# A change to a kernel

A Trainium2 kernel in Tile for eight cores. Each change is traced through the code before it is run; then its result is given, and at the end why.

## The inputs

From the reference program:

~~~python
D_MODEL = 1024
BATCH = 1
SEQ = 256
DEPTH = 4
CHUNK = 64
N_MIXERS = 3
N_RET = (DEPTH + 2) // 3
N_CONV = (DEPTH + 1) // 3
N_SB = DEPTH // 3
RET_HEADS = 4
RET_DK = D_MODEL // RET_HEADS
RET_DV = 2 * D_MODEL // RET_HEADS
ROPE_BASE = 10000.0
CONV_WIDTH = 31
SB_HEADS = 16
SB_DH = D_MODEL // SB_HEADS
SB_BLOCK = 128
D_FF = 4 * D_MODEL
EPS = 1e-6
kernel_name = "hybrid_ret_conv_stickbreak_trunk"
_drawn_inputs = setup_float32
def setup_float32(seed: int = 0) -> dict:
    key = jax.random.key(0)
    ks = iter(jax.random.split(key, 32))
    f32 = jnp.float32
    def nrm(shape, scale):
        return jax.random.normal(next(ks), shape, f32) * scale
    def gain(shape):
        return 1.0 + 0.02 * jax.random.normal(next(ks), shape, f32)
    D = D_MODEL
    return {
        "x": jax.random.normal(next(ks), (BATCH, SEQ, D), f32),
        "norm_mix": gain((DEPTH, D)),
        "norm_ffn": gain((DEPTH, D)),
        "ret_w_in": nrm((N_RET, D, 6 * D), D ** -0.5),
        "ret_q_norm": gain((N_RET, RET_DK)),
        "ret_k_norm": gain((N_RET, RET_DK)),
        "ret_gn_w": gain((N_RET, 2 * D)),
        "ret_gn_b": nrm((N_RET, 2 * D), 0.01),
        "ret_w_out": nrm((N_RET, 2 * D, D), (2 * D) ** -0.5),
        "conv_pw1_w": nrm((N_CONV, D, 2 * D), D ** -0.5),
        "conv_pw1_b": nrm((N_CONV, 2 * D), 0.01),
        "conv_dw_w": nrm((N_CONV, CONV_WIDTH, D), CONV_WIDTH ** -0.5),
        "conv_dw_b": nrm((N_CONV, D), 0.01),
        "conv_ln_w": gain((N_CONV, D)),
        "conv_ln_b": nrm((N_CONV, D), 0.01),
        "conv_pw2_w": nrm((N_CONV, D, D), D ** -0.5),
        "conv_pw2_b": nrm((N_CONV, D), 0.01),
        "sb_w_in": nrm((N_SB, D, 3 * D), D ** -0.5),
        "sb_q_norm": gain((N_SB, SB_DH)),
        "sb_k_norm": gain((N_SB, SB_DH)),
        "sb_w_out": nrm((N_SB, D, D), D ** -0.5),
        "ffn_w1": nrm((DEPTH, D, D_FF), D ** -0.5),
        "ffn_w2": nrm((DEPTH, D_FF, D), D_FF ** -0.5),
        "final_norm": gain((D,)),
    }
def setup_float32(seed=0):
    import zlib
    import numpy as np
    out = dict(_drawn_inputs(seed))
    spreads = {}
    factors = {'ret_q_norm': 3.941,
     'ret_k_norm': 3.81,
     'ret_gn_w': 3.886,
     'ret_gn_b': 7.832,
     'conv_pw1_b': 8.0,
     'conv_dw_b': 5.859,
     'conv_ln_w': 5.426,
     'conv_ln_b': 8.0,
     'conv_pw2_b': 7.444,
     'sb_q_norm': 28.374,
     'sb_k_norm': 27.884,
     'final_norm': 8.431}
    for name, (base, spread) in spreads.items():
        noise = np.random.default_rng([zlib.crc32(name.encode()), seed]).standard_normal(out[name].shape)
        drawn = base * np.exp(spread * noise) if base else spread * noise
        out[name] = __import__('jax').numpy.asarray(drawn.astype(out[name].dtype))
    for name, factor in factors.items():
        out[name] = (out[name] * factor).astype(out[name].dtype)
    return out
def setup_inputs():
    return {k: jnp.asarray(v).astype(jnp.bfloat16) for k, v in setup_float32(0).items()}
~~~

## The kernel

This version passes the check below. Parts that the changes do not touch are left out, as marked.

~~~python
import numpy as np
import ml_dtypes
from concourse import mybir
import concourse.bass as bass
AX = ("core_a", "core_b", "hbm")
AF = mybir.ActivationFunctionType
ALU = mybir.AluOpType
F32 = mybir.dt.float32
F16 = mybir.dt.float16
BF = mybir.dt.bfloat16
EPS = 1e-6
T = 128
ALLCORES = [list(range(8))]
def input_shard_spec():
    return {
        "norm_ffn": (None, AX),
        "final_norm": (AX,),
        "ret_gn_w": (None, AX),
        "ret_gn_b": (None, AX),
        "ret_w_out": (None, AX, None),
        "conv_dw_w": (None, None, AX),
        "conv_dw_b": (None, AX),
# ... lines 23 to 30 left out
def _consts():
# ... lines 32 to 37 left out
    cb = np.concatenate([i128, neg, blk], 1).astype(ml_dtypes.bfloat16)
# ... lines 39 to 44 left out
    for r in range(8):
        lg = np.log(1.0 - 2.0 ** (-5.0 - (r // 2)))
        D = np.exp(lg * np.abs(idx[:, None] - idx[None, :])) * ((idx[:, None] // 64) <= (idx[None, :] // 64)) / 16.0
# ... lines 48 to 50 left out
def kernel(tc, ins, outs):
    nc = tc.nc
    out = outs[0]
    V, S, G, PE = nc.vector, nc.scalar, nc.gpsimd, nc.tensor
    S.preload_act_table_set("natural_log_exp_and_others")
    cb_np, ch_np, dec_np, idf_np = _consts()
    cb_d = nc.inline_tensor(cb_np, "c_bf")
    ch_d = nc.inline_tensor(ch_np, "c_fh")
    dec_d = nc.inline_tensor(dec_np, "c_dec")
    idf_d = nc.inline_tensor(idf_np, "c_idf")
    pid = nc.partition_id()
    head = pid // 2
    from contextlib import ExitStack
    with ExitStack() as es:
        wp = es.enter_context(tc.sbuf_pool(name="wp", bufs=1))
        cp = es.enter_context(tc.sbuf_pool(name="cp", bufs=1))
        xp = es.enter_context(tc.sbuf_pool(name="xp", bufs=1))
        tp = es.enter_context(tc.sbuf_pool(name="tp", bufs=2))
        pp = es.enter_context(tc.psum_pool(name="pp", bufs=1))
        def ps_mm(name):
            return pp.tile([128, 512], F32, name=name, tag="mm", bufs=5)
        def ps_sm(name):
            return pp.tile([128, 512], F32, name=name, tag="sm", bufs=3)
        def tmp(shape, dt, name, tag, bufs=2):
            return tp.tile(shape, dt, name=name, tag=tag, bufs=bufs)
        x_d = ins["x"]
        paced = []
        def dma(o, i, pace=0):
            d = nc.sync.dma_start(out=o, in_=i)
            if pace and len(paced) >= pace:
                tc.add_manual_dep(
                    d.ins,
                    paced[-pace].ins.name,
                    mybir.DependencyInfo(mybir.DependencyClass.Sync, mybir.DependencyReason.DATA),
                    reason="bound the loads in flight",
                )
            paced.append(d)
            return d
        def wload(shape, src, name, tag=None, bufs=1, pieces=1, pace=0):
            t = wp.tile(shape, BF, name=name, tag=tag or name, bufs=bufs)
            k = shape[1]
            for p in range(pieces):
                a, b = p * k // pieces, (p + 1) * k // pieces
                dma(t[:, a:b, :], src[:, a:b, :], pace)
            return t
        def kp(ap):
            return ap.rearrange("(k p) n -> p k n", p=128)
        W = {}
        def ld_ret(j, n, pace=0):
            wi = ins["ret_w_in"]
            if n == "o":
                src = kp(ins["ret_w_out"][j])
                W["o", j] = wload([128, 2, 1024], src, f"wo{j}", "wo", pieces=2, pace=pace)
                return
            if n == "v":
                t = wp.tile([128, 8, 512], BF, name=f"wv{j}", tag="wv", bufs=1)
                for h, off in enumerate((pid * 256 + 2048, head * 1024 + 2304 - pid * 256)):
                    for a in (0, 4):
                        dma(t[:, a : a + 4, h * 256 : h * 256 + 256], kp(wi[j, :, bass.ds(off, 256)])[:, a : a + 4, :], pace)
                W["v", j] = t
                return
            off = {"q": head * 256, "k": head * 256 + 1024, "g": pid * 256 + 4096}[n]
            W[n, j] = wload([128, 8, 256], kp(wi[j, :, bass.ds(off, 256)]), f"w{n}{j}", f"w{n}", pieces=2, pace=pace)
        def load_ffn(l, pace):
            W["1", l] = wload([128, 8, 512], kp(ins["ffn_w1"][l]), f"w1_{l}", "w1", bufs=3, pieces=8, pace=pace)
            W["2", l] = wload([128, 4, 1024], kp(ins["ffn_w2"][l]), f"w2_{l}", "w2", bufs=2, pieces=4, pace=pace)
        xin = [cp.tile([128, 1024], BF, name=f"xin{s}") for s in range(2)]
        cb = cp.tile([128, 384], BF, name="cb")
        ch = cp.tile([128, 640], F16, name="ch")
        vec_a = cp.tile([12, 128], BF, name="vec_a")
        xs_in = cp.tile([128, 2, 128], BF, name="xs_in")
        dec = cp.tile([128, 256], F32, name="dec")
        idf = cp.tile([128, 128], F32, name="idf")
        vec = cp.tile([24, 128], BF, name="vec")
        vec2 = cp.tile([40, 128], BF, name="vec2")
        dma(xin[0][:], x_d[0, 0:128, :])
        dma(cb[:], cb_d[:, :])
        dma(vec_a[0:8, :], ins["norm_mix"][0].rearrange("(a b) -> a b", b=128))
        dma(vec_a[8:10, :], ins["ret_q_norm"][0].rearrange("(a b) -> a b", b=128))
        dma(vec_a[10:12, :], ins["ret_k_norm"][0].rearrange("(a b) -> a b", b=128))
        dma(idf[:], idf_d[:, :])
        dma(ch[:], ch_d[:, :])
        dma(xin[1][:], x_d[0, 128:256, :])
        ld_ret(0, "k")
        ld_ret(0, "q")
        rows = [
            (0, 31, ins["conv_dw_w"][0]),
            (31, 32, ins["conv_pw1_b"][:, bass.ds(pid * 128, 128)]),
            (32, 33, ins["conv_pw1_b"][:, bass.ds(pid * 128 + 1024, 128)]),
            (33, 34, ins["conv_dw_b"][:, :]),
            (34, 35, ins["conv_ln_w"][:, :]),
            (35, 36, ins["conv_ln_b"][:, :]),
            (36, 37, ins["conv_pw2_b"][:, :]),
        ]
        for a, b, src in rows:
            dma(vec2[a:b, :], src)
        for i, nm in enumerate(("sb_q_norm", "sb_k_norm")):
            for hh in range(2):
                dma(vec2[37 + i : 38 + i, hh * 64 : hh * 64 + 64], ins[nm][:, :])
        ld_ret(0, "v")
        dma(dec[:], dec_d[bass.ds(pid * 128, 128), :])
        dma(xs_in[:], x_d[0, :, bass.ds(pid * 128, 128)].rearrange("(s p) c -> p s c", p=128))
        ld_ret(0, "g")
        for a, b, src in [
            (0, 4, ins["norm_mix"][:, bass.ds(pid * 128, 128)]),
            (4, 8, ins["norm_ffn"][:, :]),
            (8, 9, ins["final_norm"][:].rearrange("(a b) -> a b", a=1)),
            (9, 13, ins["ret_gn_w"][:, :].rearrange("j (a b) -> (j a) b", b=128)),
            (13, 17, ins["ret_gn_b"][:, :].rearrange("j (a b) -> (j a) b", b=128)),
            (17, 19, ins["ret_q_norm"][1].rearrange("(a b) -> a b", b=128)),
            (19, 21, ins["ret_k_norm"][1].rearrange("(a b) -> a b", b=128)),
        ]:
            dma(vec[a:b, :], src)
        ld_ret(0, "o")
        load_ffn(0, 3)
        wi = ins["conv_pw1_w"]
        W["cg"] = wload([128, 8, 128], kp(wi[0, :, bass.ds(pid * 128 + 1024, 128)]), "wcg", pieces=2, pace=3)
        W["ca"] = wload([128, 8, 128], kp(wi[0, :, bass.ds(pid * 128, 128)]), "wca", pieces=2, pace=3)
        W["c2"] = wload([128, 8, 128], kp(ins["conv_pw2_w"][0]), "wc2", pieces=2, pace=3)
        load_ffn(1, 3)
        wi = ins["sb_w_in"]
        for i, nm in enumerate("qkv"):
            W["s" + nm] = wload([128, 8, 128], kp(wi[0, :, bass.ds(pid * 128 + 1024 * i, 128)]), "ws" + nm, pieces=2, pace=3)
        W["so"] = wload([128, 1, 1024], kp(ins["sb_w_out"][0]), "wso", pace=3)
        load_ffn(2, 3)
        for n in "kqvgo":
            ld_ret(1, n, 3)
        load_ffn(3, 3)
        idb, neg, blk = cb[:, 0:128], cb[:, 128:256], cb[:, 256:384]
        idh = ch[:, 0:128]
        def const(shape, dt, val, name):
            t = cp.tile(shape, dt, name=name)
            G.memset(t[:], val)
            return t
        eps_t = const([128, 1], F32, EPS, "eps_t")
        one_t = const([128, 1], F32, 1.0, "one_t")
        o8 = const([8, 128], F32, 1.0 / 1024, "o8")
        onec = const([128, 1], BF, 1.0, "onec")
        onech = const([128, 1], F16, 1.0, "onech")
        c256 = const([128, 128], BF, 1.0 / 256, "c256")
        c512 = const([128, 128], BF, 1.0 / 512, "c512")
        k1024 = const([128, 128], F32, 1.0 / 1024, "k1024")
        ones_scan = const([128, 256], F32, 1.0, "ones_scan")
        hb = cp.tile([128, 30 + 256], F16, name="hb")
        G.memset(hb[:, 0:30], 0.0)
        def act(o, i, f, bias=0.0, scale=1.0):
            return S.activation(o, i, f, bias=bias, scale=scale)
        def bc2(ap, n):
            return ap.unsqueeze(1).to_broadcast([ap.shape[0], n, ap.shape[1]])
        vaT = cp.tile([128, 12], F32, name="vaT")
        pv = pp.tile([128, 12], BF, name="pv_a", tag="sm", bufs=3)
        PE.transpose(pv[:], vec_a[:], cb[0:12, 0:12])
        V.tensor_copy(vaT[:], pv[:])
        vT = cp.tile([128, 21], F32, name="vT")
        vT2 = cp.tile([128, 39], F32, name="vT2")
        def load_cols(dst, src, n, name):
            pv2 = pp.tile([128, n], BF, name=name, tag="sm", bufs=3)
            PE.transpose(pv2[:], src[0:n, :], cb[0:n, 0:n])
            V.tensor_copy(dst[:], pv2[:])
        def col(i):
            return vT[:, i : i + 1]
        def col2(i):
            return vT2[:, i : i + 1]
        def rot_tables(j):
            gq = [vaT[:, 8:9], vaT[:, 9:10]] if j == 0 else [col(17), col(18)]
            gk = [vaT[:, 10:11], vaT[:, 11:12]] if j == 0 else [col(19), col(20)]
            C = cp.tile([128, 4, 256], F16, name=f"rc{j}", tag="rc", bufs=1)
            Sn = cp.tile([128, 4, 256], F16, name=f"rs{j}", tag="rs", bufs=1)
            e = V
            for i, g in enumerate(gk + gq):
                e.tensor_scalar(C[:, i, :], ch[:, 128:384], g, None, ALU.mult)
                e.tensor_scalar(Sn[:, i, :], ch[:, 384:640], g, None, ALU.mult)
            return C, Sn
        every, part_r, ev = {}, {}, {}
        for s in range(2):
            eb_ = [xp.tile([128, 8, 128], F16, name=f"ev_{g}{s}") for g in range(2)]
            pb_ = [xp.tile([128, 8, 128], F16, name=f"pr_{g}{s}") for g in range(2)]
            sb_ = [xp.tile([8, 128], F32, name=f"st_{g}{s}") for g in range(2)]
# ... lines 229 to 231 left out
            every["c2", s] = xp.tile([128, 8, 128], F16, name=f"ev_c2{s}")
            for i, n in enumerate(["m0", "f0", "f1", "m2", "f2", "m3", "f3"]):
                part_r[n, s] = pb_[i % 2]
            ev["ln", s] = xp.tile([8, 256], F32, name=f"stl_{s}")
# ... lines 236 to 239 left out
        NL = 8
        pending = []
        def settle():
            slot, src = pending.pop(0)
            cc.wait_inc(cc.sems[n_sems + slot], G.remote_dma_broadcast_local_sem_inc, acquire_for_writing=[src[:]], block_collective=True)
        def bcast(dst, src, **kw):
            if len(pending) >= NL - 2:
                settle()
            i = n_sent[0]
            n_sent[0] += 1
            inc = cc.remote_dma_broadcast_einops(dst[:], src[:], remote_sem=cc.sems[i], local_sem=cc.sems[n_sems + i % NL], **kw)
            pending.append((i % NL, src))
            cc.wait_inc(cc.sems[i], inc, acquire=[dst[:]])
        def allgather(n, s, src):
            bcast(every[n, s], src, repeat="R p f -> S p R f")
            return every[n, s]
        def alltoall(n, s, src):
            bcast(part_r[n, s], src, rearrange="R p S f -> S p R f")
            return part_r[n, s]
        def rowgather(n, s, ps_row, m):
            st = tmp([1, m], F32, f"row_{n}{s}", f"row{m}", 3 if m == 128 else 2)
            act(st[:], ps_row, AF.Copy)
            bcast(ev[n, s], st, repeat="R p f -> S (R p) f")
            return ev[n, s]
        def rowbc(e, m, lhsT, name):
            p = ps_sm(name)
            PE.matmul(p[:, 0:m], lhsT, e[:], start=True, stop=True)
            return p
        def rsqrt(o, i, bias, scale, name):
            t = tmp(list(o.shape), F32, "ln_" + name, f"ln{o.shape[-1]}_{len(o.shape)}", 2)
            act(t[:], i, AF.Ln, bias=bias, scale=scale)
            act(o, t[:], AF.Exp, scale=-0.5)
        def sigmoid(x, shape, name):
            c = tmp(shape, F32, "sgc_" + name, f"sgc{len(shape)}", 2)
            act(c[:], x, AF.Exp, scale=-1.0)
            act(c[:], c[:], AF.Ln, bias=one_t[:])
            act(c[:], c[:], AF.Exp, scale=-1.0)
            return c
        X = [None, None]
        XP = [None, None]
        def set_pre(s, w, name, extra=None):
            xp_ = tmp([128, 128], F32, f"xpre_{name}{s}", f"xpre{s}", 2)
            if extra is None:
                V.tensor_scalar(xp_[:], X[s][:], w, None, ALU.mult)
            else:
                V.tensor_scalar(xp_[:], X[s][:], extra, w, ALU.add, ALU.mult)
            XP[s] = xp_
        def residual(s, ps_sum, w, name, bias=None):
            xw = tmp([128, 128], F16, f"xw_{name}{s}", f"xw{s}", 2)
            V.scalar_tensor_tensor(xw[:], ps_sum, w, XP[s][:], ALU.mult, ALU.add)
            e = allgather(name, s, xw)
            xn = tmp([128, 128], F32, f"x_{name}{s}", f"x{s}", 2)
            if bias is None:
                V.tensor_tensor(xn[:], ps_sum, X[s][:], ALU.add)
            else:
                V.scalar_tensor_tensor(xn[:], ps_sum, bias, X[s][:], ALU.add, ALU.add)
            X[s] = xn
            yield 0.5, 1.2
            sq = tmp([128, 128], BF, f"sq_{name}{s}", f"sq{s}", 2)
            act(sq[:], xn[:], AF.Square)
            pr = ps_sm(f"psq_{name}{s}")
            PE.matmul(pr[0:1, 0:128], onec[:], sq[:], start=True, stop=True)
            st = rowgather("x" + name, s, pr[0:1, 0:128], 128)
            HSTATE[s] = (e, st)
            yield 0.1, 0.9
        def norm_row(s, st, name, want_b=False, want_c=False):
            p = ps_sm(f"pms_{name}{s}")
            if isinstance(st, tuple):
                PE.matmul(p[:, 0:128], k1024[:], st[1][:], start=True, stop=True)
                c, c_scale = st[0][:], 1.0 / 1024
            else:
                PE.matmul(p[:, 0:128], o8[:], st[:], start=True, stop=True)
                if want_c:
                    PE.matmul(p[:, 128:129], st[:], o8[:, 0:1], start=True, stop=True)
                c, c_scale = p[:, 128:129], 1.0
            rb = tmp([128, 128], F32, f"rb_{name}{s}", f"rb{s}", 2)
            rsqrt(rb[:], p[:, 0:128], eps_t[:], 1.0, f"rb{name}{s}")
            eb = rc = vs = None
            if want_b:
                eb = tmp([128, 128], F32, f"eb_{name}{s}", f"eb{s}", 2)
                V.tensor_scalar(eb[:], p[:, 0:128], EPS, EPS, ALU.add, ALU.mult)
            if want_c:
                vs = tmp([128, 1], F32, f"vs_{name}{s}", f"vs{s}", 2)
                V.tensor_scalar(vs[:], c, c_scale, EPS, ALU.mult, ALU.add)
                rc = tmp([128, 1], F32, f"rc_{name}{s}", f"rcc{s}", 2)
                rsqrt(rc[:], vs[:], 0.0, 1.0, f"rc{name}{s}")
            return rb, eb, rc, vs
        def mm_k(po, lhs, rhs):
            n = len(lhs)
            for i in range(n):
                PE.matmul(po, lhs[i], rhs[i], start=(i == 0), stop=(i == n - 1))
        def sum_parts(pr, name):
            p = ps_sm(name)
            for r in range(8):
                PE.matmul(p[:, 0:128], idh, pr[:, r, :], start=(r == 0), stop=(r == 7))
            return p[:, 0:128]
        def out_proj(s, w, src_chunks, name, rows=None):
            rows = rows or list(range(len(src_chunks)))
            part = tmp([128, 8, 128], F16, f"part_{name}{s}", f"part{s}", 2)
            for hb_ in range(2):
                p = ps_mm(f"po_{name}{s}{hb_}")
                for m in range(4):
                    mb = hb_ * 4 + m
                    mm_k(p[:, m * 128 : (m + 1) * 128], [w[:, c, mb * 128 : (mb + 1) * 128] for c in rows], src_chunks)
                dst = part[:, hb_ * 4 : hb_ * 4 + 4, :].rearrange("p a b -> p (a b)")
                if hb_ == 0:
                    act(dst, p[:], AF.Copy)
                    yield 0.27 * len(rows), 0
                else:
                    act(dst[:, 0:256], p[:, 0:256], AF.Copy)
                    V.tensor_copy(dst[:, 256:512], p[:, 256:512])
            PR[s] = alltoall(name, s, part)
            yield 0.27 * len(rows), 2.6
        PR = [None, None]
        K2, VV, SKR, HSTATE = {}, {}, {}, {}
        def ret_layer(s, l, j, tabs, e, st):
            C, Sn = tabs
            nm = f"r{l}{s}"
            sl = slice(s * 128, (s + 1) * 128)
            kq = tp.tile([128, 4, 128], F16, name=f"kq_{nm}", tag=f"kq{s}", bufs=1)
            K2[l, s] = kq
            sq = tmp([128, 4, 128], BF, f"rsq_{nm}", "rsq", 2)
            for i, wn in enumerate(("k", "q")):
                pk = ps_mm(f"p{wn}_{nm}")
                for c in range(2):
                    mm_k(pk[:, c * 128 : (c + 1) * 128], [W[wn, j][:, k, c * 128 : (c + 1) * 128] for k in range(8)], [e[:, k, :] for k in range(8)])
# ... lines 366 to 382 left out
            v = tp.tile([128, 512], F16, name=f"v_{nm}", tag=f"v{s}", bufs=1)
# ... lines 384 to 389 left out
            skr = tp.tile([128, 1], F32, name=f"skr_{nm}", tag=f"skr{s}", bufs=1)
# ... lines 391 to 400 left out
            for sc in range(s + 1):
                kk = K2[l, sc]
                mm_k(psc[:, sc * 128 : (sc + 1) * 128], [kk[:, c, :] for c in range(2)], [kq[:, 2 + c, :] for c in range(2)])
            at = tmp([128, 2, 128], F16, f"at_{nm}", "at", 2)
            for sc in range(s + 1):
                d = dec[:, 0:128] if sc == s else dec[:, 128:256]
                V.scalar_tensor_tensor(at[:, sc, :], psc[:, sc * 128 : (sc + 1) * 128], SKR[l, sc][:], d, ALU.mult, ALU.mult)
            yield 0.25, 0
            pg = ps_mm(f"pg_{nm}")
            for c in range(2):
                mm_k(pg[:, c * 128 : (c + 1) * 128], [W["g", j][:, k, c * 128 : (c + 1) * 128] for k in range(8)], [e[:, k, :] for k in range(8)])
            yield 1.05, 0
            py = ps_mm(f"py_{nm}")
            for c in range(4):
                mm_k(py[:, c * 128 : (c + 1) * 128], [VV[l, sc][:, c * 128 : (c + 1) * 128] for sc in range(s + 1)], [at[:, sc, :] for sc in range(s + 1)])
            ysq = tmp([128, 4, 128], BF, f"ysq_{nm}", "ysq", 2)
            act(ysq[:].rearrange("p a b -> p (a b)"), py[:], AF.Square)
            gs = tmp([128, 2, 128], F32, f"gs_{nm}", "gs", 2)
            V.tensor_tensor(gs[:], pg[:, 0:256].rearrange("p (a b) -> p a b", a=2), bc2(rb[:], 2), ALU.mult)
            V.tensor_scalar(gs[:], gs[:], -80.0, None, ALU.max)
            sg = sigmoid(gs[:], [128, 2, 128], nm)
            V.tensor_tensor(sg[:], sg[:], gs[:], ALU.mult)
            ya = tmp([128, 2, 128], F32, f"ya_{nm}", "ya", 2)
            sgb = tmp([128, 2, 128], F16, f"sgb_{nm}", "sgb", 2)
            for c in range(2):
                V.scalar_tensor_tensor(ya[:, c, :], py[:, c * 128 : (c + 1) * 128], col(9 + 2 * j + c), sg[:, c, :], ALU.mult, ALU.mult)
                act(sgb[:, c, :], sg[:, c, :], AF.Copy, scale=col(13 + 2 * j + c))
            pst = ps_sm(f"pst_{nm}")
            PE.matmul(pst[:, 0:128], idf[:], epsb[:], start=True, stop=False)
            yield 0.5, 0.5
            for c in range(4):
                PE.matmul(pst[:, 0:128], c512[:], ysq[:, c, :], start=False, stop=(c == 3))
            rs = tmp([128, 128], F32, f"rs_{nm}", "rsg", 2)
            rsqrt(rs[:], pst[:, 0:128], 0.0, 1.0, f"gn{nm}")
            yg = tmp([128, 2, 128], F16, f"yg_{nm}", "yg", 2)
            V.tensor_tensor(yg[:], ya[:], bc2(rs[:], 2), ALU.mult)
            yield 0.3, 1.4
            yield from out_proj(s, W["o", j], [sgb[:, c, :] for c in range(2)] + [yg[:, c, :] for c in range(2)], f"m{l}", [0, 1, 0, 1])
            yield from residual(s, sum_parts(PR[s], f"psum_{nm}"), col(4 + l), f"f{l}")
        def ffn(s, l):
            e, st = HSTATE[s]
            nm = f"f{l}{s}"
            set_pre(s, col(l + 1) if l < 3 else col(8), nm)
            tt = tmp([128, 4, 128], F16, f"tt_{nm}", "tt", 2)
            rb = None
            for h2 in range(2):
                p = ps_mm(f"pz_{nm}{h2}")
                for m in range(2):
                    mb = h2 * 2 + m
                    mm_k(p[:, m * 128 : (m + 1) * 128], [W["1", l][:, k, mb * 128 : (mb + 1) * 128] for k in range(8)], [e[:, k, :] for k in range(8)])
                if h2 == 0:
                    rb = norm_row(s, st, f"f{l}")[0]
                u = tmp([128, 2, 128], F32, f"u_{nm}{h2}", "u", 2)
                V.scalar_tensor_tensor(u[:], p[:, 0:256].rearrange("p (a b) -> p a b", a=2), 0.0, bc2(rb[:], 2), ALU.max, ALU.mult)
                act(tt[:, h2 * 2 : h2 * 2 + 2, :], u[:], AF.Square)
            yield 2.3, 0.9
            yield from out_proj(s, W["2", l], [tt[:, c, :] for c in range(4)], f"f{l}")
            nxt, w = (f"m{l + 1}", col(l + 1)) if l < 3 else ("fin", col(8))
            yield from residual(s, sum_parts(PR[s], f"psum_{nm}"), w, nxt)
        def conv_layer(s, diag):
            e, st = HSTATE[s]
            nm = f"c{s}"
            set_pre(s, col(5), nm, extra=col2(36))
            pa = ps_mm(f"pag_{nm}")
            for i, wn in enumerate(("cg", "ca")):
                mm_k(pa[:, i * 128 : (i + 1) * 128], [W[wn][:, k, :] for k in range(8)], [e[:, k, :] for k in range(8)])
            rb = norm_row(s, st, "m1")[0]
            ag = tmp([128, 2, 128], F32, f"ag_{nm}", "agc", 2)
            V.tensor_tensor(ag[:], pa[:, 0:256].rearrange("p (a b) -> p a b", a=2), bc2(rb[:], 2), ALU.mult)
            gt = tmp([128, 128], F32, f"gt_{nm}", "gtc", 2)
            V.tensor_scalar(gt[:], ag[:, 0, :], col2(32), -80.0, ALU.add, ALU.max)
            sg = sigmoid(gt[:], [128, 128], nm)
            V.scalar_tensor_tensor(hb[:, 30 + s * 128 : 158 + s * 128], ag[:, 1, :], col2(31), sg[:], ALU.add, ALU.mult)
            yield 1.3, 2.2
            po = ps_mm(f"pcv_{nm}")
            mm_k(po[:, 0:128], [diag[:, t, :] for t in range(31)], [hb[:, s * 128 + t : s * 128 + t + 128] for t in range(31)])
            o16 = tmp([128, 128], F16, f"o16_{nm}", "o16", 2)
            osq = tmp([128, 128], BF, f"osq_{nm}", "osq", 2)
            V.tensor_scalar(o16[:], po[:, 0:128], col2(33), None, ALU.add)
            act(osq[:], po[:, 0:128], AF.Square, bias=col2(33))
            yield 2.0, 0.5
            pst = ps_sm(f"pst_{nm}")
            PE.matmul(pst[0:1, 0:128], onech[:], o16[:], start=True, stop=True)
            PE.matmul(pst[0:1, 128:256], onec[:], osq[:], start=True, stop=True)
            est = rowgather("ln", s, pst[0:1, 0:256], 256)
            yield 0.1, 1.6
            pm = rowbc(est, 256, o8[:], f"pln_{nm}")
            msq = tmp([128, 128], F32, f"msq_{nm}", "msq", 2)
            act(msq[:], pm[:, 0:128], AF.Square)
            V.tensor_tensor(msq[:], pm[:, 128:256], msq[:], ALU.subtract)
            V.tensor_scalar(msq[:], msq[:], 0.0, EPS, ALU.max, ALU.add)
            rs = tmp([128, 128], F32, f"rs_{nm}", "rsg", 2)
            rsqrt(rs[:], msq[:], 0.0, 1.0, f"ln{nm}")
            yn = tmp([128, 128], F32, f"yn_{nm}", "ync", 2)
            V.tensor_tensor(yn[:], o16[:], pm[:, 0:128], ALU.subtract)
            V.tensor_scalar(yn[:], yn[:], col2(34), None, ALU.mult)
            V.tensor_tensor(yn[:], yn[:], rs[:], ALU.mult)
            V.tensor_scalar(yn[:], yn[:], col2(35), -80.0, ALU.add, ALU.max)
            sg = sigmoid(yn[:], [128, 128], nm + "b")
            h2 = tmp([128, 128], F16, f"h2_{nm}", "h2", 2)
            V.tensor_tensor(h2[:], sg[:], yn[:], ALU.mult)
            e2 = allgather("c2", s, h2)
            yield 0.4, 5.5
            p = ps_sm(f"pw2_{nm}")
            mm_k(p[:, 0:128], [W["c2"][:, k, :] for k in range(8)], [e2[:, k, :] for k in range(8)])
            yield from residual(s, p[:, 0:128], col(5), "f1", bias=col2(36))
        SBK, SBV = {}, {}
        def sb_layer(s, gq):
# ... lines 509 to 520 left out
            v = tp.tile([128, 128], F16, name=f"sv_{nm}", tag=f"sv{s}", bufs=1)
# ... lines 522 to 529 left out
            kn = tp.tile([128, 128], F16, name=f"kn_{nm}", tag=f"kn{s}", bufs=1)
# ... lines 531 to 558 left out
            pt = pp.tile([128, 4, 128], F16, name=f"pt_{nm}", tag="sm", bufs=3)
# ... lines 560 to 565 left out
            y = tmp([128, 128], F16, f"sy_{nm}", "sy", 2)
            py = ps_sm(f"spy_{nm}")
            for h in range(2):
                hs = slice(h * 64, h * 64 + 64)
                mm_k(py[hs, 0:128], [SBV[sc][:, hs] for sc in range(s + 1)], [awt[:, h * 2 + sc, :] for sc in range(s + 1)])
            act(y[:], py[:, 0:128], AF.Copy)
            yield 0.2, 0.4
            yield from out_proj(s, W["so"], [y[:]], "m2")
            yield from residual(s, sum_parts(PR[s], f"psum_{nm}"), col(6), "f2")
        def embed(s):
            ss = tmp([128, 1], F32, f"ss{s}", "ss", 2)
            junk = tmp([128, 1024], BF, f"junk{s}", "b2k", 2)
            e = every["c2", s]
            for h2 in range(2):
                pt = pp.tile([128, 4, 128], BF, name=f"pt0{s}{h2}", tag="mm", bufs=5)
                for c in range(4):
                    PE.transpose(pt[:, c, :], xin[s][:, (h2 * 4 + c) * 128 : (h2 * 4 + c + 1) * 128], idb)
                for c in range(4):
                    cc_ = h2 * 4 + c
                    if c % 2 == 0:
                        V.tensor_scalar(e[:, cc_, :], pt[:, c, :], vaT[:, cc_ : cc_ + 1], None, ALU.mult)
                    else:
                        act(e[:, cc_, :], pt[:, c, :], AF.Copy, scale=vaT[:, cc_ : cc_ + 1])
            S.activation(junk[:], xin[s][:], AF.Square, accum_out=ss[:])
            dss = tmp([128, 128], F32, f"dss{s}", "dss", 2)
            V.tensor_scalar(dss[:], idf[:], ss[:], None, ALU.mult)
            return e, (ss, dss)
        def embed_x(s):
            px = pp.tile([128, 128], BF, name=f"px{s}", tag="sm", bufs=3)
            PE.transpose(px[:], xs_in[:, s, :], idb)
            x0 = tmp([128, 128], F32, f"x0{s}", f"x{s}", 2)
            V.tensor_copy(x0[:], px[:])
            X[s] = x0
            set_pre(s, col(4), f"e{s}")
        def final(s):
            e, st = HSTATE[s]
            ot = tmp([128, 1024], BF, f"ot{s}", "b2k", 2)
            pts = []
            for h2 in range(2):
                pt = pp.tile([128, 4, 128], F16, name=f"ptf{s}{h2}", tag="mm", bufs=5)
# ... lines 606 to 612 left out
            for h2 in range(2):
# ... lines 614 to 617 left out
                else:
                    act(dst, srcv, AF.Copy, scale=rc[:])
            nc.sync.dma_start(out=out[0, s * 128 : (s + 1) * 128, :], in_=ot[:])
        shared = {}
        def once(key, make):
            if key not in shared:
                shared[key] = make()
            return shared[key]
        def make_diag():
            diag = cp.tile([128, 31, 128], BF, name="diag")
            for t in range(0, 31, 8):
                m = min(8, 31 - t)
                G.tensor_tensor(diag[:, t : t + m, :], bc2(idb, m), vT2[:, t : t + m].unsqueeze(2).to_broadcast([128, m, 128]), ALU.mult)
            return diag
        def make_gq():
            gq = cp.tile([128, 1], F32, name="gq_sb")
            V.tensor_scalar(gq[:], col2(37), 0.125, None, ALU.mult)
            return gq
        def network(s):
            e, st = embed(s)
            tabs = once("rot0", lambda: rot_tables(0))
            yield 0.5, 1.0
            ret0 = ret_layer(s, 0, 0, tabs, e, st)
            for i in range(5):
                yield next(ret0)
                if i == 1:
                    once("cols2", lambda: load_cols(vT2, vec2, 39, "pv_c"))
                    once("diag", make_diag)
            once("cols", lambda: load_cols(vT, vec, 21, "pv_b"))
            embed_x(s)
            yield from ret0
            diag = shared["diag"]
            yield from ffn(s, 0)
            yield from conv_layer(s, diag)
            yield from ffn(s, 1)
            yield from sb_layer(s, once("gq", make_gq))
            tabs = once("rot1", lambda: rot_tables(1))
            yield from ffn(s, 2)
            set_pre(s, col(7), f"r3{s}")
            e, st = HSTATE[s]
            yield from ret_layer(s, 3, 1, tabs, e, st)
            yield from ffn(s, 3)
            final(s)
        with tc.manual_schedule(engines={mybir.EngineType.PE}):
            gens = {0: network(0), 1: network(1)}
            ready = {0: 0.0, 1: 2.5}
# ... lines 664 to 682 left out
~~~

## The check

Each version is built for the chip and then run in the instruction-level simulator with its race detector on. The run must end, and the outputs must be finite and agree with the reference within bounds. A version can fail by a data race, a semaphore race, a deadlock, NaN or inf, wrong values, a read of memory that it has not written, or a refusal by the build. The simulator fills memory that was never written with NaN and refuses most reads of bytes that still belong to an earlier tile. Tile gives a tile its slot at its first write; tiles of one tag take their slots in the order in which the code first writes them, while other ready work may be reordered; a deadlock over slots is found when the kernel is built. The race detector takes semaphore waits and drains, with what follows from them, as order. Queue order serves between TensorE's matmuls and transposes, except in the row-tile case below; on another engine it does not order a compute instruction's write after an earlier compute instruction's read, whatever the distance. It also counts as data races, when nothing orders them, two engines on one PSUM bank and 32-partition quadrant, reads included; two matmuls from different row tiles of one tiling mode into one bank and quadrant; and two Pool instructions in which different Q7 cores both read or both write the same 16 partitions, the cores being counted from each operand's start partition. A wait on an engine's compute instruction covers its earlier compute instructions. Most reads of SBUF or PSUM bytes last written under another tensor's name are refused, padding included.

## Change 1, to the kernel above

~~~diff
--- before.py
+++ after.py
@@ -75,8 +75,8 @@
             return tp.tile(shape, dt, name=name, tag=tag, bufs=bufs)
         x_d = ins["x"]
         paced = []
-        def dma(o, i, pace=0):
-            d = nc.sync.dma_start(out=o, in_=i)
+        def dma(o, i, pace=0, eng=None):
+            d = (eng or nc.sync).dma_start(out=o, in_=i)
             if pace and len(paced) >= pace:
                 tc.add_manual_dep(
                     d.ins,
@@ -89,6 +89,12 @@
         def wload(shape, src, name, tag=None, bufs=1, pieces=1, pace=0):
             t = wp.tile(shape, BF, name=name, tag=tag or name, bufs=bufs)
             k = shape[1]
+            if pieces > k:
+                n2 = shape[2] * k // pieces
+                for a in range(k):
+                    for c in range(0, shape[2], n2):
+                        dma(t[:, a, c : c + n2], src[:, a, c : c + n2], pace)
+                return t
             for p in range(pieces):
                 a, b = p * k // pieces, (p + 1) * k // pieces
                 dma(t[:, a:b, :], src[:, a:b, :], pace)
@@ -100,65 +106,52 @@
             wi = ins["ret_w_in"]
             if n == "o":
                 src = kp(ins["ret_w_out"][j])
-                W["o", j] = wload([128, 2, 1024], src, f"wo{j}", "wo", pieces=2, pace=pace)
+                W["o", j] = wload([128, 2, 1024], src, f"wo{j}", "wo", pieces=4 if pace else 2, pace=pace)
                 return
             if n == "v":
                 t = wp.tile([128, 8, 512], BF, name=f"wv{j}", tag="wv", bufs=1)
                 for h, off in enumerate((pid * 256 + 2048, head * 1024 + 2304 - pid * 256)):
-                    for a in (0, 4):
-                        dma(t[:, a : a + 4, h * 256 : h * 256 + 256], kp(wi[j, :, bass.ds(off, 256)])[:, a : a + 4, :], pace)
+                    m = 2 if pace else 4
+                    for a in range(0, 8, m):
+                        dma(t[:, a : a + m, h * 256 : h * 256 + 256], kp(wi[j, :, bass.ds(off, 256)])[:, a : a + m, :], pace)
                 W["v", j] = t
                 return
             off = {"q": head * 256, "k": head * 256 + 1024, "g": pid * 256 + 4096}[n]
-            W[n, j] = wload([128, 8, 256], kp(wi[j, :, bass.ds(off, 256)]), f"w{n}{j}", f"w{n}", pieces=2, pace=pace)
+            W[n, j] = wload([128, 8, 256], kp(wi[j, :, bass.ds(off, 256)]), f"w{n}{j}", f"w{n}", pieces=4 if pace else 2, pace=pace)
         def load_ffn(l, pace):
             W["1", l] = wload([128, 8, 512], kp(ins["ffn_w1"][l]), f"w1_{l}", "w1", bufs=3, pieces=8, pace=pace)
-            W["2", l] = wload([128, 4, 1024], kp(ins["ffn_w2"][l]), f"w2_{l}", "w2", bufs=2, pieces=4, pace=pace)
+            W["2", l] = wload([128, 4, 1024], kp(ins["ffn_w2"][l]), f"w2_{l}", "w2", bufs=2, pieces=8, pace=pace)
         xin = [cp.tile([128, 1024], BF, name=f"xin{s}") for s in range(2)]
         cb = cp.tile([128, 384], BF, name="cb")
         ch = cp.tile([128, 640], F16, name="ch")
-        vec_a = cp.tile([12, 128], BF, name="vec_a")
+        vec_a = cp.tile([16, 128], BF, name="vec_a")
         xs_in = cp.tile([128, 2, 128], BF, name="xs_in")
         dec = cp.tile([128, 256], F32, name="dec")
         idf = cp.tile([128, 128], F32, name="idf")
-        vec = cp.tile([24, 128], BF, name="vec")
-        vec2 = cp.tile([40, 128], BF, name="vec2")
+        vec = cp.tile([17, 128], BF, name="vec")
+        vec2 = cp.tile([8, 128], BF, name="vec2")
+        vec3 = cp.tile([31, 128], BF, name="vec3")
         dma(xin[0][:], x_d[0, 0:128, :])
-        dma(cb[:], cb_d[:, :])
-        dma(vec_a[0:8, :], ins["norm_mix"][0].rearrange("(a b) -> a b", b=128))
-        dma(vec_a[8:10, :], ins["ret_q_norm"][0].rearrange("(a b) -> a b", b=128))
-        dma(vec_a[10:12, :], ins["ret_k_norm"][0].rearrange("(a b) -> a b", b=128))
-        dma(idf[:], idf_d[:, :])
+        dma(cb[:], cb_d[:, :], eng=S)
+        dma(vec_a[0:8, :], ins["norm_mix"][0].rearrange("(a b) -> a b", b=128), eng=S)
+        dma(vec_a[8:12, :], ins["ret_q_norm"][:, :].rearrange("j (a b) -> (j a) b", b=128), eng=S)
+        dma(vec_a[12:16, :], ins["ret_k_norm"][:, :].rearrange("j (a b) -> (j a) b", b=128), eng=S)
+        dma(idf[:], idf_d[:, :], eng=S)
+        ld_ret(0, "k")
         dma(ch[:], ch_d[:, :])
+        ld_ret(0, "q")
         dma(xin[1][:], x_d[0, 128:256, :])
-        ld_ret(0, "k")
-        ld_ret(0, "q")
-        rows = [
-            (0, 31, ins["conv_dw_w"][0]),
-            (31, 32, ins["conv_pw1_b"][:, bass.ds(pid * 128, 128)]),
-            (32, 33, ins["conv_pw1_b"][:, bass.ds(pid * 128 + 1024, 128)]),
-            (33, 34, ins["conv_dw_b"][:, :]),
-            (34, 35, ins["conv_ln_w"][:, :]),
-            (35, 36, ins["conv_ln_b"][:, :]),
-            (36, 37, ins["conv_pw2_b"][:, :]),
-        ]
-        for a, b, src in rows:
-            dma(vec2[a:b, :], src)
-        for i, nm in enumerate(("sb_q_norm", "sb_k_norm")):
-            for hh in range(2):
-                dma(vec2[37 + i : 38 + i, hh * 64 : hh * 64 + 64], ins[nm][:, :])
         ld_ret(0, "v")
         dma(dec[:], dec_d[bass.ds(pid * 128, 128), :])
         dma(xs_in[:], x_d[0, :, bass.ds(pid * 128, 128)].rearrange("(s p) c -> p s c", p=128))
         ld_ret(0, "g")
+        dma(vec3[:], ins["conv_dw_w"][0])
         for a, b, src in [
             (0, 4, ins["norm_mix"][:, bass.ds(pid * 128, 128)]),
             (4, 8, ins["norm_ffn"][:, :]),
             (8, 9, ins["final_norm"][:].rearrange("(a b) -> a b", a=1)),
             (9, 13, ins["ret_gn_w"][:, :].rearrange("j (a b) -> (j a) b", b=128)),
             (13, 17, ins["ret_gn_b"][:, :].rearrange("j (a b) -> (j a) b", b=128)),
-            (17, 19, ins["ret_q_norm"][1].rearrange("(a b) -> a b", b=128)),
-            (19, 21, ins["ret_k_norm"][1].rearrange("(a b) -> a b", b=128)),
         ]:
             dma(vec[a:b, :], src)
         ld_ret(0, "o")
@@ -167,6 +160,17 @@
         W["cg"] = wload([128, 8, 128], kp(wi[0, :, bass.ds(pid * 128 + 1024, 128)]), "wcg", pieces=2, pace=3)
         W["ca"] = wload([128, 8, 128], kp(wi[0, :, bass.ds(pid * 128, 128)]), "wca", pieces=2, pace=3)
         W["c2"] = wload([128, 8, 128], kp(ins["conv_pw2_w"][0]), "wc2", pieces=2, pace=3)
+        dma(vec2[0:2, :], ins["conv_pw1_b"][0].rearrange("(h c) -> h c", h=2)[:, bass.ds(pid * 128, 128)])
+        for a, src in [
+            (2, ins["conv_dw_b"][:, :]),
+            (3, ins["conv_ln_w"][:, :]),
+            (4, ins["conv_ln_b"][:, :]),
+            (5, ins["conv_pw2_b"][:, :]),
+            (6, ins["sb_q_norm"][:, :].unsqueeze(1).to_broadcast([1, 2, 64])),
+            (7, ins["sb_k_norm"][:, :].unsqueeze(1).to_broadcast([1, 2, 64])),
+        ]:
+            dst = vec2[a : a + 1, :]
+            dma(dst if a < 6 else dst.rearrange("p (a b) -> p a b", a=2), src)
         load_ffn(1, 3)
         wi = ins["sb_w_in"]
         for i, nm in enumerate("qkv"):
@@ -197,12 +201,13 @@
             return S.activation(o, i, f, bias=bias, scale=scale)
         def bc2(ap, n):
             return ap.unsqueeze(1).to_broadcast([ap.shape[0], n, ap.shape[1]])
-        vaT = cp.tile([128, 12], F32, name="vaT")
-        pv = pp.tile([128, 12], BF, name="pv_a", tag="sm", bufs=3)
-        PE.transpose(pv[:], vec_a[:], cb[0:12, 0:12])
+        vaT = cp.tile([128, 16], F32, name="vaT")
+        pv = pp.tile([128, 16], BF, name="pv_a", tag="sm", bufs=3)
+        PE.transpose(pv[:], vec_a[:], cb[0:16, 0:16])
         V.tensor_copy(vaT[:], pv[:])
-        vT = cp.tile([128, 21], F32, name="vT")
-        vT2 = cp.tile([128, 39], F32, name="vT2")
+        vT = cp.tile([128, 17], F32, name="vT")
+        vT2 = cp.tile([128, 8], F32, name="vT2")
+        vT3 = cp.tile([128, 31], F32, name="vT3")
         def load_cols(dst, src, n, name):
             pv2 = pp.tile([128, n], BF, name=name, tag="sm", bufs=3)
             PE.transpose(pv2[:], src[0:n, :], cb[0:n, 0:n])
@@ -210,10 +215,10 @@
         def col(i):
             return vT[:, i : i + 1]
         def col2(i):
-            return vT2[:, i : i + 1]
+            return vT2[:, i - 31 : i - 30]
         def rot_tables(j):
-            gq = [vaT[:, 8:9], vaT[:, 9:10]] if j == 0 else [col(17), col(18)]
-            gk = [vaT[:, 10:11], vaT[:, 11:12]] if j == 0 else [col(19), col(20)]
+            gq = [vaT[:, 8 + 2 * j + c : 9 + 2 * j + c] for c in range(2)]
+            gk = [vaT[:, 12 + 2 * j + c : 13 + 2 * j + c] for c in range(2)]
             C = cp.tile([128, 4, 256], F16, name=f"rc{j}", tag="rc", bufs=1)
             Sn = cp.tile([128, 4, 256], F16, name=f"rs{j}", tag="rs", bufs=1)
             e = V
@@ -333,23 +338,22 @@
             for r in range(8):
                 PE.matmul(p[:, 0:128], idh, pr[:, r, :], start=(r == 0), stop=(r == 7))
             return p[:, 0:128]
-        def out_proj(s, w, src_chunks, name, rows=None):
-            rows = rows or list(range(len(src_chunks)))
+        def out_proj(s, w, src_chunks, name):
             part = tmp([128, 8, 128], F16, f"part_{name}{s}", f"part{s}", 2)
-            for hb_ in range(2):
-                p = ps_mm(f"po_{name}{s}{hb_}")
-                for m in range(4):
-                    mb = hb_ * 4 + m
-                    mm_k(p[:, m * 128 : (m + 1) * 128], [w[:, c, mb * 128 : (mb + 1) * 128] for c in rows], src_chunks)
-                dst = part[:, hb_ * 4 : hb_ * 4 + 4, :].rearrange("p a b -> p (a b)")
-                if hb_ == 0:
-                    act(dst, p[:], AF.Copy)
-                    yield 0.27 * len(rows), 0
+            for i, (m0, m1) in enumerate(((0, 4), (4, 6), (6, 8))):
+                p = ps_mm(f"po_{name}{s}{i}")
+                n = (m1 - m0) * 128
+                for m in range(m0, m1):
+                    mm_k(p[:, (m - m0) * 128 : (m - m0 + 1) * 128], [w[:, c, m * 128 : (m + 1) * 128] for c in range(len(src_chunks))], src_chunks)
+                dst = part[:, m0:m1, :].rearrange("p a b -> p (a b)")
+                if i == 1:
+                    V.tensor_copy(dst, p[:, 0:n])
                 else:
-                    act(dst[:, 0:256], p[:, 0:256], AF.Copy)
-                    V.tensor_copy(dst[:, 256:512], p[:, 256:512])
+                    act(dst, p[:, 0:n], AF.Copy)
+                if i == 0:
+                    yield 0.27 * len(src_chunks), 0
             PR[s] = alltoall(name, s, part)
-            yield 0.27 * len(rows), 2.6
+            yield 0.27 * len(src_chunks), 2.6
         PR = [None, None]
         K2, VV, SKR, HSTATE = {}, {}, {}, {}
         def ret_layer(s, l, j, tabs, e, st):
@@ -410,18 +414,23 @@
             for c in range(2):
                 mm_k(pg[:, c * 128 : (c + 1) * 128], [W["g", j][:, k, c * 128 : (c + 1) * 128] for k in range(8)], [e[:, k, :] for k in range(8)])
             yield 1.05, 0
-            py = ps_mm(f"py_{nm}")
-            for c in range(4):
-                mm_k(py[:, c * 128 : (c + 1) * 128], [VV[l, sc][:, c * 128 : (c + 1) * 128] for sc in range(s + 1)], [at[:, sc, :] for sc in range(s + 1)])
+            pys = []
             ysq = tmp([128, 4, 128], BF, f"ysq_{nm}", "ysq", 2)
-            act(ysq[:].rearrange("p a b -> p (a b)"), py[:], AF.Square)
+            for h in range(2):
+                py = ps_mm(f"py_{nm}{h}")
+                for c in range(2):
+                    c0 = (h * 2 + c) * 128
+                    mm_k(py[:, c * 128 : (c + 1) * 128], [VV[l, sc][:, c0 : c0 + 128] for sc in range(s + 1)], [at[:, sc, :] for sc in range(s + 1)])
+                act(ysq[:, 2 * h : 2 * h + 2, :].rearrange("p a b -> p (a b)"), py[:, 0:256], AF.Square)
+                pys.append(py)
+            py = pys[0]
             gs = tmp([128, 2, 128], F32, f"gs_{nm}", "gs", 2)
             V.tensor_tensor(gs[:], pg[:, 0:256].rearrange("p (a b) -> p a b", a=2), bc2(rb[:], 2), ALU.mult)
             V.tensor_scalar(gs[:], gs[:], -80.0, None, ALU.max)
             sg = sigmoid(gs[:], [128, 2, 128], nm)
             V.tensor_tensor(sg[:], sg[:], gs[:], ALU.mult)
             ya = tmp([128, 2, 128], F32, f"ya_{nm}", "ya", 2)
-            sgb = tmp([128, 2, 128], F16, f"sgb_{nm}", "sgb", 2)
+            sgb = tmp([128, 2, 128], F32, f"sgb_{nm}", "sgb", 2)
             for c in range(2):
                 V.scalar_tensor_tensor(ya[:, c, :], py[:, c * 128 : (c + 1) * 128], col(9 + 2 * j + c), sg[:, c, :], ALU.mult, ALU.mult)
                 act(sgb[:, c, :], sg[:, c, :], AF.Copy, scale=col(13 + 2 * j + c))
@@ -433,9 +442,11 @@
             rs = tmp([128, 128], F32, f"rs_{nm}", "rsg", 2)
             rsqrt(rs[:], pst[:, 0:128], 0.0, 1.0, f"gn{nm}")
             yg = tmp([128, 2, 128], F16, f"yg_{nm}", "yg", 2)
-            V.tensor_tensor(yg[:], ya[:], bc2(rs[:], 2), ALU.mult)
+            for c in range(2):
+                V.tensor_tensor(ya[:, c, :], ya[:, c, :], rs[:], ALU.mult)
+                V.tensor_tensor(yg[:, c, :], ya[:, c, :], sgb[:, c, :], ALU.add)
             yield 0.3, 1.4
-            yield from out_proj(s, W["o", j], [sgb[:, c, :] for c in range(2)] + [yg[:, c, :] for c in range(2)], f"m{l}", [0, 1, 0, 1])
+            yield from out_proj(s, W["o", j], [yg[:, c, :] for c in range(2)], f"m{l}")
             yield from residual(s, sum_parts(PR[s], f"psum_{nm}"), col(4 + l), f"f{l}")
         def ffn(s, l):
             e, st = HSTATE[s]
@@ -461,16 +472,17 @@
             e, st = HSTATE[s]
             nm = f"c{s}"
             set_pre(s, col(5), nm, extra=col2(36))
-            pa = ps_mm(f"pag_{nm}")
+            pa = [ps_mm(f"pa{wn}_{nm}") for wn in ("cg", "ca")]
             for i, wn in enumerate(("cg", "ca")):
-                mm_k(pa[:, i * 128 : (i + 1) * 128], [W[wn][:, k, :] for k in range(8)], [e[:, k, :] for k in range(8)])
+                mm_k(pa[i][:, 0:128], [W[wn][:, k, :] for k in range(8)], [e[:, k, :] for k in range(8)])
             rb = norm_row(s, st, "m1")[0]
-            ag = tmp([128, 2, 128], F32, f"ag_{nm}", "agc", 2)
-            V.tensor_tensor(ag[:], pa[:, 0:256].rearrange("p (a b) -> p a b", a=2), bc2(rb[:], 2), ALU.mult)
             gt = tmp([128, 128], F32, f"gt_{nm}", "gtc", 2)
-            V.tensor_scalar(gt[:], ag[:, 0, :], col2(32), -80.0, ALU.add, ALU.max)
+            V.tensor_tensor(gt[:], pa[0][:, 0:128], rb[:], ALU.mult)
+            V.tensor_scalar(gt[:], gt[:], col2(32), -80.0, ALU.add, ALU.max)
             sg = sigmoid(gt[:], [128, 128], nm)
-            V.scalar_tensor_tensor(hb[:, 30 + s * 128 : 158 + s * 128], ag[:, 1, :], col2(31), sg[:], ALU.add, ALU.mult)
+            ag = tmp([128, 128], F32, f"ag_{nm}", "agc", 1)
+            V.tensor_tensor(ag[:], pa[1][:, 0:128], rb[:], ALU.mult)
+            V.scalar_tensor_tensor(hb[:, 30 + s * 128 : 158 + s * 128], ag[:], col2(31), sg[:], ALU.add, ALU.mult)
             yield 1.3, 2.2
             po = ps_mm(f"pcv_{nm}")
             mm_k(po[:, 0:128], [diag[:, t, :] for t in range(31)], [hb[:, s * 128 + t : s * 128 + t + 128] for t in range(31)])
@@ -575,17 +587,16 @@
         def embed(s):
             ss = tmp([128, 1], F32, f"ss{s}", "ss", 2)
             junk = tmp([128, 1024], BF, f"junk{s}", "b2k", 2)
-            e = every["c2", s]
+            e = tmp([128, 8, 128], F16, f"e0{s}", f"part{s}", 2)
             for h2 in range(2):
                 pt = pp.tile([128, 4, 128], BF, name=f"pt0{s}{h2}", tag="mm", bufs=5)
                 for c in range(4):
                     PE.transpose(pt[:, c, :], xin[s][:, (h2 * 4 + c) * 128 : (h2 * 4 + c + 1) * 128], idb)
-                for c in range(4):
-                    cc_ = h2 * 4 + c
-                    if c % 2 == 0:
-                        V.tensor_scalar(e[:, cc_, :], pt[:, c, :], vaT[:, cc_ : cc_ + 1], None, ALU.mult)
-                    else:
-                        act(e[:, cc_, :], pt[:, c, :], AF.Copy, scale=vaT[:, cc_ : cc_ + 1])
+                if h2 == 0:
+                    V.tensor_tensor(e[:, 0:4, :], pt[:], vaT[:, 0:4].unsqueeze(2).to_broadcast([128, 4, 128]), ALU.mult)
+                else:
+                    for c in range(4):
+                        act(e[:, 4 + c, :], pt[:, c, :], AF.Copy, scale=vaT[:, 4 + c : 5 + c])
             S.activation(junk[:], xin[s][:], AF.Square, accum_out=ss[:])
             dss = tmp([128, 128], F32, f"dss{s}", "dss", 2)
             V.tensor_scalar(dss[:], idf[:], ss[:], None, ALU.mult)
@@ -627,7 +638,7 @@
             diag = cp.tile([128, 31, 128], BF, name="diag")
             for t in range(0, 31, 8):
                 m = min(8, 31 - t)
-                G.tensor_tensor(diag[:, t : t + m, :], bc2(idb, m), vT2[:, t : t + m].unsqueeze(2).to_broadcast([128, m, 128]), ALU.mult)
+                G.tensor_tensor(diag[:, t : t + m, :], bc2(idb, m), vT3[:, t : t + m].unsqueeze(2).to_broadcast([128, m, 128]), ALU.mult)
             return diag
         def make_gq():
             gq = cp.tile([128, 1], F32, name="gq_sb")
@@ -640,14 +651,14 @@
             ret0 = ret_layer(s, 0, 0, tabs, e, st)
             for i in range(5):
                 yield next(ret0)
-                if i == 1:
-                    once("cols2", lambda: load_cols(vT2, vec2, 39, "pv_c"))
-                    once("diag", make_diag)
-            once("cols", lambda: load_cols(vT, vec, 21, "pv_b"))
+            once("cols3", lambda: load_cols(vT3, vec3, 31, "pv_d"))
+            once("diag", make_diag)
+            once("cols", lambda: load_cols(vT, vec, 17, "pv_b"))
             embed_x(s)
             yield from ret0
             diag = shared["diag"]
             yield from ffn(s, 0)
+            once("cols2", lambda: load_cols(vT2, vec2, 8, "pv_c"))
             yield from conv_layer(s, diag)
             yield from ffn(s, 1)
             yield from sb_layer(s, once("gq", make_gq))
~~~

### Trace

**Step 1. The hunks, in order.**
1. `dma` gains `eng`, so some loads issue from `S`.
2. `wload` gains a branch for `pieces > k`.
3. `ld_ret`: paced "o" has 4 pieces, paced "v" takes 2 rows per DMA, paced q/k/g have 4 pieces. `load_ffn`: "2" has 8 pieces.
4. `vec_a` goes to 16 rows, `vec` to 17, `vec2` to 8, and `vec3` [31,128] is new; the early loads are reordered and the `vec2` loads move after `wc2`.
5. `vaT` 16, `vT` 17, `vT2` 8, `vT3` 31 columns; `col2` and `rot_tables` are re-indexed.
6. `out_proj`: three "mm" tiles and no `rows`.
7. `ret_layer`: `py` is split over two "mm" tiles, `sgb` is F32, `yg` is a sum.
8. `conv_layer`: two "mm" tiles `pa`, and `ag` is [128,128] with bufs 1.
9. `embed`: `e` is a `part{s}` tile, and half 0 is one `V.tensor_tensor`.
10. `make_diag` reads `vT3`; the `once` calls move.

**Step 2. DMA from `S`.** The Trainium skill's DMA page lists ACT as an HWDGE issuer, and `cb`, `vec_a` and `idf` are plain uncast copies. Does the manual dependency survive? `paced` still receives every `d`, and each edge points three entries back, to an earlier-traced load. No edge points forward.

**Step 3. `wload` pieces.** For w2: k = 4, pieces = 8, n2 = 1024*4//8 = 512. First trip a=0, c=0 writes `t[:, 0, 0:512]`; a middle trip writes `t[:, 2, 0:512]`; the last writes `t[:, 3, 512:1024]`. That is eight loads covering 4×1024. For wo: k = 2, pieces = 4, n2 = 512, four loads covering 2×1024. For q/k/g with 4 pieces, (a,b) is (0,2)…(6,8). For "v" with m = 2, a = 0,2,4,6 in each of two halves. Every byte is written.

**Step 4. The vector rows.** `vec_a`: rows 0–7 are `norm_mix[0]`; `ret_q_norm` is [2,256], giving (j a) = 4 rows at 8–11; `ret_k_norm` gives 12–15. `rot_tables(1)` reads 10, 11 and 14, 15, the j=1 rows. `vec` fills rows 0–16. `vec2` fills 0–1, then 2 to 7 singly. `vec3` takes 31 rows from `conv_dw_w[0]`. The transposes read 16, 17, 8 and 31 rows, exactly those filled.

`col2(i)` is column i−31: 31→0 (pw1_b first half at `pid*128`), 32→1 (second half, 1024 on), 33→2 dw_b, 34→3, 35→4, 36→5 pw2_b, 37→6 q norm. The k norm would be 38→7; its reader is in the omitted part of `sb_layer`. The source [1,64] broadcast to [1,2,64] repeats a source, which the Trainium skill's DMA page permits; the destination names each element once.

**Step 5. The odd transpose widths.** Does n = 31 or 17 in bf16 spill? The Trainium skill's PSUM page says an odd count zeroes the half-word after the last element. The tile starts a bank and the slot is one 2 KiB bank, so the half-word at byte 62 or 34 is padding; `V.tensor_copy` reads only n columns. No live bytes are hit.

**Step 6. Who writes before each reader?** `vT3` is made after five `next(ret0)`, directly before `make_diag`. `t` runs 0, 8, 16, 24 with m = 8, 8, 8, 7, ending at 31. `vT` keeps its place, before `embed_x`. Is `vT2` read earlier than its new place? Printed readers are `conv_layer` (including `set_pre(... col2(36))`) and `make_gq`, both after `once("cols2")`. The left-out ret lines cannot be checked. `network(1)` finds each load done by whichever generator came first, and that trace position precedes its own reads.

Can the late `vec2` load wait on a weight slot? Before it come only `load_ffn(0)` and weights that are the first of their tags: w1 has 3 slots and w2 has 2, so none waits. The first slot reuse is w2_2, later.

**Step 7. `out_proj`.** i=0: m 0–3, n = 512, ACT copy. i=1: m 4–5, n = 256, V copy to `part[:, 4:6]`. i=2: m 6–7, n = 256, ACT copy to 6:8. Indices `(m - m0)*128` run 0–384 and 0–128. ACT and V now read different banks. Each group has its own start and stop, and groups in one tile run in sequence. There are still two yields. Do three tiles starve the five slots? Each is freed by a copy that needs no later PE instruction.

**Step 8. `py` and the sum.** h=0 uses c0 = 0, 128; h=1 uses 256, 384, and `ysq[:, 2h:2h+2]` fills all four chunks. `py = pys[0]` holds chunks 0 and 1, the ones `ya` used before. `pys[1]` is freed by its Square. Old product: W·sgb + W·yg with rows 0,1,0,1; new: W·(ya·rs + sgb). This is the same linear sum, with F32 addends. `ya` in place has identical input and output patterns; `rs` is [128,128] per c. All operands start at partition 0.

**Step 9. `conv_layer`.** Both `pa` tiles wait on `rb`, whose PE matmul follows them in the same segment and uses tag "sm". Could two held "mm" tiles plus the peer's exceed five? Printed code of the peer parks no "mm" tile over a yield whose reader needs later PE work: `pg` needs only the earlier `rb`, `py` needs `sg`. Omitted ret and sb lines could hold some; that stays a small unknown. `ag` bufs 1: written by V and read by the following V op, with `sg` made earlier from `gt`, so the second stream merely waits. Gate and bias arithmetic are unchanged.

**Step 10. `embed`.** The V op has one PSUM input `pt` (bf16) and one SBUF input, `vaT[:, 0:4]` broadcast; out is F16 in SBUF. Columns 4–7 go through ACT. Slots of `part{s}`: e0 in 0, m0 in 1, f0 waits for e0. e0's last printed reader is `pg`, issued before m0's projection, so there is no cycle. Then f1 waits for m0's send, two parts apart as before. That send is covered by `settle`, whose wait precedes later sends and needs none of the new tile. `every["c2"]` now has only its remote write, and its reader follows `cc.wait_inc(... acquire=[dst[:]])`.

**Step 11. "sm" tiles at the moved loads.** `pv_d`, `pv_b` and `px` each free on a V copy. Is `pst` held there? `ya` reads `col(9 + ...)` before the yield that parks `pst`, and `vT` exists only after five nexts in the accepted order. So the five nexts stop earlier, and stream 0 does not hold it. At `pv_c` a peer may hold one `pst`, leaving two slots.

**Step 12. Space and Pool.** `sgb` adds 1024 B; `agc` drops 2048 to 512 B; the vector tiles change by a few hundred bytes. Net growth is below zero or about it. The moved Pool ops start at partition 0 in every operand, so each core keeps its own partitions.

**Step 13. Weighing.** No printed line yields a fault. The riskiest new access is e0 sharing `part{s}` with send buffers; it closes because e0 is read only locally by matmuls issued before f0's copies, and the slot release waits for them. The remainder is the altered interleaving and the omitted holders of "mm". The forecast is that the version meets the check.

Verdict before the run: it passes the check (chance of passing: 80 in 100).

### Result

The version passed the check.

## Why change 1 passed

A near version deadlocked:

~~~text
concourse.bass_interp.DeadlockException: Deadlock detected!
Tile part_m31_2421 (needed by I-2431, InstActivation from kernel.py::201) is waiting for a slot of tag 'part1' of pool 'tp' (bufs=1); all of that tag's slots are held by part_f21_1996.
If the tiles on a line above must be live at the same time, raise bufs= for their tag or give some of them another tag.
Core 0, ins I-2445, InstRemoteDMABroadcastHostgenTriggerAnt from kernel.py::255 deadlocked waiting for instruction I-2431, InstActivation from kernel.py::201 to complete in instruction I-2445
[cut]
~~~

From that version to this one:

~~~diff
--- before.py
+++ after.py
@@ -340,5 +340,5 @@
             return p[:, 0:128]
         def out_proj(s, w, src_chunks, name):
-            part = tmp([128, 8, 128], F16, f"part_{name}{s}", f"part{s}", 1)
+            part = tmp([128, 8, 128], F16, f"part_{name}{s}", f"part{s}", 2)
             for i, (m0, m1) in enumerate(((0, 4), (4, 6), (6, 8))):
                 p = ps_mm(f"po_{name}{s}{i}")
@@ -588,5 +588,5 @@
             ss = tmp([128, 1], F32, f"ss{s}", "ss", 2)
             junk = tmp([128, 1024], BF, f"junk{s}", "b2k", 2)
-            e = cp.tile([128, 8, 128], F16, name=f"e0{s}")
+            e = tmp([128, 8, 128], F16, f"e0{s}", f"part{s}", 2)
             for h2 in range(2):
                 pt = pp.tile([128, 4, 128], BF, name=f"pt0{s}{h2}", tag="mm", bufs=5)
~~~

The place most easily broken is the `part{s}` tag, which now also holds `e0{s}` while its other tiles are sources of remote sends. A sent `part` frees its slot only through `settle()`, which `bcast` calls when `len(pending) >= NL - 2`, that is six pending. Read by program order, a source is settled at the sixth later send, before that send's trigger but after the code that fills its tile.

With one slot, the near version's `part_m31` had to wait for `part_f21`. Stream 1 itself sends only two things between them, the `allgather` and the `rowgather`, and `part_m31` is its third; for the settling of `part_f21` not to stand behind the send of `part_m31`, stream 0 would have to make at least three sends in between, and the lines that order the streams are left out. The message names the held slot, the waiting activation I-2431, and broadcast I-2445 waiting for I-2431. The wait in `settle()` has `block_collective=True`, so it runs on Pool and holds the collective's later sends. Likely the settling of `part_f21` stood behind that send, which waits for the activation, which waits for the slot.

Two slots, kept by `part = tmp([128, 8, 128], F16, f"part_{name}{s}", f"part{s}", 2)`, put the dependence two parts back. From m2 to m3 that is the sixth send in one stream alone, so any send of the other stream between them settles m2 earlier. `e0` is never sent: its slot frees after local reads, ending in `pg` among the printed lines. The tag, its one slot and the holder come from the message; the send counts come from the code.

The trace in hindsight. Step 10 decided it: it looked at `e0` in `part{s}` and the reuse "two parts apart". It closed the sends with "whose wait precedes later sends" without counting that `settle` runs at the sixth later send, so the margin that bufs=2 buys was not shown. Step 7's freeing copies also write `part`, so they need its slot; step 7 left that to step 10. Steps 6 and 9 left readers and holders in omitted lines open; the pass settles that no slot deadlock arises there when the kernel is built, and no unwritten read in the simulator. It settles nothing about the chip.

To carry over. When a tile joins a tag whose other tiles are sources of remote sends released by a delayed settle, count the sends between one use of a slot and its next, and compare that with how many later sends the settle needs.
